# A change to a kernel

A Trainium2 kernel in Tile for eight cores. Each change is traced through the code before it is run; then its result is given, and at the end why.

## The inputs

From the reference program:

~~~python
D_MODEL = 1024
BATCH = 1
SEQ = 512
DEPTH = 1
SSM_WIDTH = 512
SSM_GROUP = 16
SSM_GROUPS = SSM_WIDTH // SSM_GROUP
SSM_STATE = 64
DT_MIN = 0.001
DT_MAX = 0.1
N_HEADS = 8
N_KV_HEADS = 2
HEAD_DIM = 64
Q_PER_KV = N_HEADS // N_KV_HEADS
ATTN_WIDTH = N_HEADS * HEAD_DIM
KV_WIDTH = N_KV_HEADS * HEAD_DIM
WINDOW = 128
BLOCK = 128
SPLITS = (SSM_WIDTH,
          SSM_WIDTH + ATTN_WIDTH,
          SSM_WIDTH + ATTN_WIDTH + KV_WIDTH,
          SSM_WIDTH + ATTN_WIDTH + 2 * KV_WIDTH,
          SSM_WIDTH + ATTN_WIDTH + 2 * KV_WIDTH + D_MODEL)
IN_COLS = SSM_WIDTH + ATTN_WIDTH + 2 * KV_WIDTH + 2 * D_MODEL
N_GROUPS = 4
EXPERTS_PER_GROUP = 4
N_EXPERTS = N_GROUPS * EXPERTS_PER_GROUP
TOP_K = 2
D_EXPERT = 256
EPS = 1e-6
NEG = -1e30
kernel_name = "hybrid_s5_swa_sink_hmoe"
~~~

The reference program's inputs, by name, type and shape, before any split over the cores:

~~~text
x: bfloat16 [1, 512, 1024]
norm_mix: bfloat16 [1, 1024]
w_in: bfloat16 [1, 1024, 3328]
ssm_lam_re: bfloat16 [1, 32, 64]
ssm_lam_im: bfloat16 [1, 32, 64]
ssm_log_dt: bfloat16 [1, 32]
ssm_b_re: bfloat16 [1, 32, 64, 16]
ssm_b_im: bfloat16 [1, 32, 64, 16]
ssm_c_re: bfloat16 [1, 32, 16, 64]
ssm_c_im: bfloat16 [1, 32, 16, 64]
ssm_d: bfloat16 [1, 512]
w_ssm_glu_val: bfloat16 [1, 512, 1024]
w_ssm_glu_gate: bfloat16 [1, 512, 1024]
q_norm: bfloat16 [1, 64]
k_norm: bfloat16 [1, 64]
attn_sinks: bfloat16 [1, 8]
w_attn_up: bfloat16 [1, 512, 1024]
w_out: bfloat16 [1, 1024, 1024]
norm_ffn: bfloat16 [1, 1024]
w_coarse: bfloat16 [1, 1024, 4]
w_fine: bfloat16 [1, 1024, 16]
w_expert_up: bfloat16 [1, 16, 1024, 512]
w_expert_down: bfloat16 [1, 16, 256, 1024]
~~~

## The kernel

This version passes the check below. Parts that the changes do not touch are left out, as marked.

~~~python
import numpy as np
import ml_dtypes
import concourse.bass as bass
from concourse import mybir
F32 = mybir.dt.float32
BF = mybir.dt.bfloat16
ACT = mybir.ActivationFunctionType
ALU = mybir.AluOpType
AX = mybir.AxisListType
ALL = [list(range(8))]
EIGHT = ("core_a", "core_b", "hbm")
EPS = 1e-6
TWO_PI = 6.283185
MAGIC = 12582912.0
def input_shard_spec():
    return {
        "ssm_lam_re": (None, EIGHT, None),
        "ssm_lam_im": (None, EIGHT, None),
        "ssm_log_dt": (None, EIGHT),
        "ssm_b_re": (None, EIGHT, None, None),
        "ssm_b_im": (None, EIGHT, None, None),
        "ssm_c_re": (None, EIGHT, None, None),
# ... lines 23 to 57 left out
def kernel(tc, ins, outs):
    nc = tc.nc
    out = outs[0]
    V, S, G, T, SY = nc.vector, nc.scalar, nc.gpsimd, nc.tensor, nc.sync
# ... lines 62 to 70 left out
    ) as PS:
        def mm(name="mm"):
            return PS.tile([128, 512], F32, name=name, tag="mm", bufs=2)
        def sm(name="sm", dt=F32):
            return PS.tile([128, 512 if dt == F32 else 1024], dt, name=name, tag="sm", bufs=3)
        def gt_(name):
            return PS.tile([128, 512], F32, name=name, tag="gt", bufs=1)
        def yy(name):
            return PS.tile([128, 2, 512], F32, name=name, tag="yy", bufs=1)
        win = ins["w_in"][0].rearrange("(k p) c -> p k c", p=128)
        xt = P.tile([128, 4, 1024], BF, name="xt", tag="xt_pk")
        xr = ins["x"][0].rearrange("(b p) d -> p b d", p=128)
        w1 = P.tile([128, 8, 256], BF, name="w1", tag="w1")
        cst = P.tile([128, 256], F32, name="cst")
        cb = P.tile([128, 512], BF, name="cb")
        nat = P.tile([12, 128], BF, name="nat")
        nat2 = P.tile([10, 128], BF, name="nat2")
        ldt = P.tile([2, 2], BF, name="ldt")
        bri = P.tile([128, 2, 2, 16], BF, name="bri")
        cn = P.tile([32, 2, 128], BF, name="cn")
        dd = P.tile([16, 4], BF, name="dd")
        sinkb = P.tile([128, 1], BF, name="sinkb")
        zsel = P.tile([64, 4, 240], BF, name="zsel")
        S.dma_start(out=cb[:], in_=cbdram[:])
        SY.dma_start(out=xt[:, 0, :], in_=xr[:, 0, :])
        S.dma_start(out=nat[0:8, :], in_=ins["norm_mix"][0].rearrange("(k p) -> k p", p=128))
        for i, n in enumerate(("ssm_lam_re", "ssm_lam_im")):
            S.dma_start(out=nat[8 + 2 * i : 10 + 2 * i, :], in_=ins[n][0].rearrange("(j g) s -> j (g s)", j=2))
        S.dma_start(out=cst[:], in_=cdram[:])
        for i, n in enumerate(("ssm_b_re", "ssm_b_im")):
            S.dma_start(out=bri[:, i], in_=ins[n][0].rearrange("(j g) s h -> (g s) j h", j=2))
        G.dma_start(out=ldt[:], in_=ins["ssm_log_dt"][0].rearrange("(j g) -> g j", j=2))
        for i, n in enumerate(("ssm_c_re", "ssm_c_im")):
            for j in range(2):
                G.dma_start(
                    out=cn[16 * j : 16 * j + 16, i, :].rearrange("h (g s) -> h g s", g=2),
                    in_=ins[n][0, 2 * j : 2 * j + 2].rearrange("g h s -> h g s"),
                )
        V.memset(nat2[:], 0.0)
        offs = (pid * 64 + 512, (pid // 4) * 64 + 1024, (pid // 4) * 64 + 1152, pid * 64)
        for i, o in enumerate(offs):
            SY.dma_start(out=w1[:, :, 64 * i : 64 * i + 64], in_=win[:, :, bass.ds(o, 64)])
        for b in range(1, 4):
            SY.dma_start(out=xt[:, b, :], in_=xr[:, b, :])
        SY.dma_start(out=nat2[0:8, :], in_=ins["norm_ffn"][0].rearrange("(k p) -> k p", p=128))
        SY.dma_start(out=nat2[8:9, 0:64], in_=ins["q_norm"][:, :])
        SY.dma_start(out=nat2[9:10, 0:64], in_=ins["k_norm"][:, :])
        SY.dma_start(out=sinkb[:], in_=ins["attn_sinks"][0:1, 0:1].to_broadcast([128, 1]))
        SY.dma_start(out=dd[:], in_=ins["ssm_d"][0].rearrange("(g h) -> h g", h=16))
        bias = P.tile([128, 256], BF, name="bias")
        gsel = P.tile([64, 3, 128], BF, name="gsel")
        SY.dma_start(out=bias[:], in_=bdram[bass.ds(pid, 1)].rearrange("o p n -> (o p) n"))
        SY.dma_start(out=zsel[:], in_=zdram[:])
        SY.dma_start(out=gsel[:], in_=gdram[bass.ds(pid, 1)].rearrange("o p i n -> (o p) i n"))
        wgs = [P.tile([128, 8, 1024], BF, name=f"wg{i}", tag=f"wg{i}") for i in range(2)]
        for h in range(4):
            SY.dma_start(
                out=wgs[h // 2][:, :, 512 * (h % 2) : 512 * (h % 2) + 512], in_=win[:, :, 1280 + 512 * h : 1792 + 512 * h]
            )
        wz = [P.tile([128, 4, 1024], BF, name=f"wz{i}", tag=f"wz{i}") for i in range(3)]
        for i, n in ((2, "w_attn_up"), (1, "w_ssm_glu_gate"), (0, "w_ssm_glu_val")):
            for r in range(8):
                SY.dma_start(
                    out=wz[i][16 * r : 16 * r + 16],
                    in_=ins[n][0, 64 * r : 64 * r + 64].rearrange("(g h) d -> h g d", h=16),
                )
        wo = P.tile([128, 8, 1024], BF, name="wo")
        for h in range(2):
            SY.dma_start(
                out=wo[:, 4 * h : 4 * h + 4], in_=ins["w_out"][0, 512 * h : 512 * h + 512].rearrange("(k p) d -> p k d", p=128)
            )
        wrb = P.tile([128, 8, 20], BF, name="wrb")
        SY.dma_start(out=wrb[:, :, 0:4], in_=ins["w_coarse"][0].rearrange("(k p) c -> p k c", p=128))
        SY.dma_start(out=wrb[:, :, 4:20], in_=ins["w_fine"][0].rearrange("(k p) c -> p k c", p=128))
        identf = cst[:, 0:128]
        mask8 = cst[:, 128:136]
        csel = cst[:, 136:152]
        tau = cst[:, 152:169]
        cgrid = cst[:, 169:233]
        mhalf = cst[:, 233:249]
        identb = cb[:, 0:128]
        m8e = cb[:, 128:256]
        selq = cb[0:2, 256:384]
        onesb = cb[:, 384:512]
        kz = P.tile([16, 4, 2, 240], BF, name="kz")
        G.memset(kz[:], 0.0)
        pe = [P.tile([128, 2, 256], F32, name=f"pe{i}", tag=f"pe{i}") for i in range(2)]
        G.memset(pe[0][:, 0, 0:128], 0.0)
        ET = mybir.EngineType
        order = tc.manual_schedule(engines={ET.PE, ET.Activation, ET.DVE})
        order.__enter__()
        pn = sm("pn", BF)
        T.transpose(pn[:, 0:12], nat[:], identb[0:12, 0:12])
        prm = P.tile([128, 12], F32, name="prm")
        V.tensor_copy(prm[:], pn[:, 0:12])
        gmix = prm[:, 0:8]
        lamf = prm[:, 8:12].rearrange("p (i j) -> p i j", i=2)
        pdt = mm("pdt")
        T.matmul(pdt[:, 0:2], selq, ldt[:], start=True, stop=True)
        dt = P.tile([128, 2], F32, name="dt")
        S.activation(dt[:], pdt[:, 0:2], ACT.Exp)
        ldv = P.tile([128, 2, 2], F32, name="ldv")
        V.tensor_tensor(ldv[:], lamf, dt[:].unsqueeze(1).to_broadcast([128, 2, 2]), op=ALU.mult)
        vt = P.tile([128, 2], F32, name="vt")
        V.tensor_scalar(vt[:], ldv[:, 1, :], 1.0 / (2 * np.pi), None, op0=ALU.mult)
        mag = P.tile([128, 2, 17], F32, name="mag")
        for j in range(2):
            S.activation(mag[:, j, :], tau, ACT.Exp, scale=ldv[:, 0, j : j + 1])
        v8 = P.tile([128, 2], F32, name="v8")
        v8r = P.tile([128, 2], F32, name="v8r")
        V.tensor_scalar(v8[:], vt[:], 8.0, None, op0=ALU.mult)
        V.tensor_scalar(v8r[:], v8[:], MAGIC, MAGIC, op0=ALU.add, op1=ALU.subtract)
        V.tensor_tensor(v8[:], v8[:], v8r[:], op=ALU.subtract)
        NP = 81
        ph = P.tile([128, 2, 2, NP], F32, name="ph")
        phr = P.tile([128, 2, 2, NP], F32, name="phr")
        sc = P.tile([128, 2, 2, NP], F32, name="sc")
        for j in range(2):
            V.tensor_scalar(ph[:, 0, j, 0:17], tau, vt[:, j : j + 1], None, op0=ALU.mult)
            V.tensor_scalar(ph[:, 0, j, 17:81], cgrid, v8[:, j : j + 1], None, op0=ALU.mult)
        V.tensor_scalar(ph[:, 1], ph[:, 0], 0.25, None, op0=ALU.add)
        V.tensor_scalar(phr[:], ph[:], MAGIC, MAGIC, op0=ALU.add, op1=ALU.subtract)
        V.tensor_tensor(ph[:], ph[:], phr[:], op=ALU.subtract)
        S.activation(sc[:], ph[:], ACT.Sin, scale=TWO_PI)
        xT = P.tile([128, 8, 512], BF, name="xT", tag="xT_e4")
        w1h = P.tile([128, 8, 256], BF, name="w1h", tag="w1h")
        w1l = P.tile([128, 8, 256], BF, name="w1l")
        ssx = P.tile([128, 4], F32, name="ssx")
        junk = P.tile([128, 1024], BF, name="junk")
        def xtr(b):
            bs = slice(128 * b, 128 * b + 128)
            pt = sm("pt", BF)
            for k in range(8):
                T.transpose(pt[:, 128 * k : 128 * k + 128], xt[:, b, 128 * k : 128 * k + 128], identb)
            dst, src = xT[:, :, bs], pt[:].rearrange("p (k n) -> p k n", k=8)
            if b % 2:
                V.tensor_copy(dst, src)
            else:
                S.copy(dst, src)
        def wsplit(ks):
            for k in ks:
                S.activation(w1h[:, k, :], w1[:, k, :], ACT.Copy, scale=gmix[:, k : k + 1])
                V.scalar_tensor_tensor(
                    w1l[:, k, :], w1[:, k, :], gmix[:, k : k + 1], w1h[:, k, :], op0=ALU.mult, op1=ALU.subtract
                )
        def xsq(b):
            S.activation(junk[:], xt[:, b, :], ACT.Square, accum_out=ssx[:, b : b + 1])
        pjt = yy("pj")
        pj = [pjt[:, h] for h in range(2)]
        def proj(b):
            bs = slice(128 * b, 128 * b + 128)
            n = 0
            for w in (w1h, w1l):
                for k in range(8):
                    T.matmul(
                        pj[b // 2][:, 256 * (b % 2) : 256 * (b % 2) + 192],
                        xT[:, k, bs],
                        w[:, k, 0:192],
                        start=(n == 0),
                        stop=(n == 15),
                    )
                    n += 1
        xtr(0)
        pn2 = sm("pn2", BF)
        for i in range(2):
            T.transpose(pn2[:, 32 * i : 32 * i + 32], cn[:, i, :], identb[0:32, 0:32])
        cf = P.tile([128, 2, 2, 16], F32, name="cf")
        nci_t = P.tile([128, 2, 16], F32, name="nci")
        V.tensor_copy(cf[:].rearrange("p a b c -> p (a b c)"), pn2[:, 0:64])
        V.tensor_scalar(nci_t[:], cf[:, 1], -1.0, None, op0=ALU.mult)
        wsplit(range(4))
        lb = P.tile([128, 2, 2, 17], F32, name="lb")
        V.tensor_tensor(lb[:, 0], sc[:, 1, :, 0:17], mag[:], op=ALU.mult)
        V.tensor_tensor(lb[:, 1], sc[:, 0, :, 0:17], mag[:], op=ALU.mult)
        xtr(1)
        wsplit(range(4, 8))
        xtr(2)
        xtr(3)
        proj(0)
        proj(1)
        pn3 = sm("pn3", BF)
        T.transpose(pn3[:, 0:10], nat2[:], identb[0:10, 0:10])
        for b in range(4):
            xsq(b)
        prm2 = P.tile([128, 10], F32, name="prm2")
        V.tensor_copy(prm2[:], pn3[:, 0:10])
        g2 = prm2[:, 0:8]
        sink = P.tile([128, 1], F32, name="sink")
        gq = P.tile([64, 1], F32, name="gq")
        V.tensor_copy(sink[:], sinkb[:])
        V.tensor_scalar(gq[:], prm2[0:64, 8:9], prm2[0:64, 9:10], 0.125, op0=ALU.mult, op1=ALU.mult)
        lr, li = lamf[:, 0, :], lamf[:, 1, :]
        t2 = P.tile([128, 10, 2], F32, name="t2")
        den, nr, bwr, bwi = t2[:, 7], t2[:, 0], t2[:, 8], t2[:, 9]
        V.tensor_scalar(nr, lb[:, 0, :, 1], -1.0, None, op0=ALU.add)
        ni = lb[:, 1, :, 1]
        V.tensor_tensor(t2[:, 1], lr, lr, op=ALU.mult)
        V.tensor_tensor(t2[:, 2], li, li, op=ALU.mult)
        V.tensor_tensor(den, t2[:, 1], t2[:, 2], op=ALU.add)
        V.reciprocal(den, den)
        V.tensor_tensor(t2[:, 1], nr, lr, op=ALU.mult)
        V.tensor_tensor(t2[:, 2], ni, li, op=ALU.mult)
        V.tensor_tensor(t2[:, 3], t2[:, 1], t2[:, 2], op=ALU.add)
        V.tensor_tensor(t2[:, 4], ni, lr, op=ALU.mult)
        V.tensor_tensor(t2[:, 5], nr, li, op=ALU.mult)
        V.tensor_tensor(t2[:, 6], t2[:, 4], t2[:, 5], op=ALU.subtract)
        V.tensor_tensor(bwr, t2[:, 3], den, op=ALU.mult)
        V.tensor_tensor(bwi, t2[:, 6], den, op=ALU.mult)
        lw = P.tile([128, 2, 2, 8], F32, name="lw")
        la = P.tile([128, 2, 2, 8], F32, name="la")
# ... lines 281 to 284 left out
        V.tensor_tensor(la[:, 0], lie, wi_b, op=ALU.mult)
        V.tensor_tensor(lw[:, 0], lw[:, 0], la[:, 0], op=ALU.subtract)
        V.tensor_tensor(lw[:, 1], lre, wi_b, op=ALU.mult)
        V.tensor_tensor(la[:, 1], lie, wr_b, op=ALU.mult)
        V.tensor_tensor(lw[:, 1], lw[:, 1], la[:, 1], op=ALU.add)
        brif = P.tile([128, 2, 2, 16], F32, name="brif")
        G.tensor_copy(brif[:], bri[:])
        qc = P.tile([128, 2, 2, 9, 16], F32, name="qc")
        qct = P.tile([128, 2, 9, 16], F32, name="qct")
        R9 = [128, 2, 9, 16]
        ar = lb[:, 0, :, 0:9].unsqueeze(3).to_broadcast(R9)
        ai = lb[:, 1, :, 0:9].unsqueeze(3).to_broadcast(R9)
        cr = cf[:, 0].unsqueeze(2).to_broadcast(R9)
        ci = cf[:, 1].unsqueeze(2).to_broadcast(R9)
        nci = nci_t[:].unsqueeze(2).to_broadcast(R9)
        G.tensor_tensor(qc[:, 0], ar, cr, op=ALU.mult)
        G.tensor_tensor(qct[:], ai, ci, op=ALU.mult)
        G.tensor_tensor(qc[:, 0], qc[:, 0], qct[:], op=ALU.subtract)
        G.tensor_tensor(qct[:], ai, cr, op=ALU.mult)
        G.tensor_tensor(qc[:, 1], ar, nci, op=ALU.mult)
        G.tensor_tensor(qc[:, 1], qc[:, 1], qct[:], op=ALU.subtract)
        pb = P.tile([128, 2, 2, 8, 16], F32, name="pb")
        pbt = P.tile([128, 2, 8, 16], F32, name="pbt")
        R8 = [128, 2, 8, 16]
        lwr = lw[:, 0].unsqueeze(3).to_broadcast(R8)
        lwi = lw[:, 1].unsqueeze(3).to_broadcast(R8)
        br = brif[:, 0].unsqueeze(2).to_broadcast(R8)
        bi = brif[:, 1].unsqueeze(2).to_broadcast(R8)
        def prep_pb():
            V.tensor_tensor(pb[:, 0], lwr, br, op=ALU.mult)
            V.tensor_tensor(pbt[:], lwi, bi, op=ALU.mult)
            V.tensor_tensor(pb[:, 0], pb[:, 0], pbt[:], op=ALU.subtract)
            V.tensor_tensor(pb[:, 1], lwr, bi, op=ALU.mult)
            V.tensor_tensor(pbt[:], lwi, br, op=ALU.mult)
            V.tensor_tensor(pb[:, 1], pb[:, 1], pbt[:], op=ALU.add)
        qch = P.tile([128, 2, 2, 9, 16], BF, name="qch")
        qcl = P.tile([128, 2, 2, 9, 16], BF, name="qcl")
        pbh7 = P.tile([128, 2, 2, 16], BF, name="pbh7")
        pbl7 = P.tile([128, 2, 2, 16], BF, name="pbl7")
        def prep_hl():
            S.copy(qch[:], qc[:])
            G.tensor_tensor(qcl[:], qc[:], qch[:], op=ALU.subtract)
            V.tensor_copy(pbh7[:], pb[:, :, :, 7, :])
            V.tensor_tensor(pbl7[:], pb[:, :, :, 7, :], pbh7[:], op=ALU.subtract)
        msx = P.tile([128, 4], F32, name="msx")
        epm = P.tile([128, 4], F32, name="epm")
        rx = P.tile([128, 4], F32, name="rx")
        V.tensor_scalar(msx[:], ssx[:], 1.0 / 1024, EPS, op0=ALU.mult, op1=ALU.add)
        V.tensor_scalar(epm[:], msx[:], EPS, None, op0=ALU.mult)
        G.tensor_tensor(rx[:], msx[:], mhalf[:, 0:4], op=ALU.pow)
        mt = P.tile([128, 4, 2, 128], BF, name="mt")
        kzf = P.tile([16, 4, 128], F32, name="kzf")
        ddf = P.tile([16, 4], F32, name="ddf")
        G.tensor_copy(ddf[:], dd[:])
        def prep_k():
            kp = [gt_("kp0"), mm("kp1")]
            for j in range(2):
                for q in range(2):
                    hp = slice(64 * q, 64 * q + 64)
                    n = 0
                    for i in range(2):
                        for a, c in ((pbh7, qch), (pbh7, qcl), (pbl7, qch)):
                            T.matmul(
                                kp[q][0:16, 128 * j : 128 * j + 128],
                                a[hp, i, j, :],
                                c[hp, i, j, 0:8, :].rearrange("p a b -> p (a b)"),
                                start=(n == 0),
                                stop=(n == 5),
                            )
                            n += 1
            kq = kzf[:].rearrange("p (j q) n -> p q j n", q=2)
            for q in range(2):
                S.copy(kq[:, q], kp[q][0:16, 0:256].rearrange("p (j n) -> p j n", j=2))
            for g in range(4):
                V.scalar_tensor_tensor(
                    kzf[:, g, 0:16], identf[0:16, 0:16], ddf[:, g : g + 1], kzf[:, g, 0:16], op0=ALU.mult, op1=ALU.add
                )
            S.copy(kz[:, :, 0, 112:240], kzf[:])
            G.tensor_tensor(kz[:, :, 1, 112:240], kzf[:], kz[:, :, 0, 112:240], op=ALU.subtract)
            for t in range(8):
                G.dma_start(out=mt[16 * t : 16 * t + 16], in_=kz[:, :, :, 112 - 16 * t : 240 - 16 * t])
        pbTh = P.tile([128, 4, 128], BF, name="pbTh")
        pbTl = P.tile([128, 4, 128], BF, name="pbTl")
        def prep_pbT():
            pp = sm("pp")
            for i in range(2):
                for j in range(2):
                    c0 = 128 * (2 * i + j)
                    T.transpose(pp[:, c0 : c0 + 128], pb[:, i, j].rearrange("p a b -> p (a b)"), identf)
            ppv = pp[:].rearrange("p (a n) -> p a n", a=4)
            S.copy(pbTh[:], ppv)
            V.tensor_tensor(pbTl[:], ppv, pbTh[:], op=ALU.subtract)
        decay = P.tile([128, 2, 2, 64], F32, name="decay")
        def prep_decay():
            for i in range(2):
                G.tensor_copy(decay[:, i], mag[:, :, 8:9].to_broadcast([128, 2, 64]))
            G.memset(decay[:, :, :, 0:1], 0.0)
        crr = P.tile([128, 4, 16], F32, name="crr")
        crh = P.tile([128, 4, 16], BF, name="crh")
        crl = P.tile([128, 4, 16], BF, name="crl")
        r128 = P.tile([128, 64], F32, name="r128")
        rown = P.tile([128, 64], F32, name="rown")
        mown = P.tile([128, 128], BF, name="mown")
        def prep_r():
            V.tensor_tensor(
                crr[:],
                csel.unsqueeze(1).to_broadcast([128, 4, 16]),
                rx[:].unsqueeze(2).to_broadcast([128, 4, 16]),
                op=ALU.mult,
            )
            V.tensor_copy(crh[:], crr[:])
            V.tensor_tensor(crl[:], crr[:], crh[:], op=ALU.subtract)
            G.tensor_copy(mown[:], mask8[:, bass.ds(pid, 1)].to_broadcast([128, 128]))
            pr = sm("pr")
            for c0, m in ((0, m8e), (64, mown[:])):
                for b in range(4):
                    o = pr[:, c0 + 16 * b : c0 + 16 * b + 16]
                    T.matmul(o, m, crh[:, b, :], start=True, stop=False)
                    T.matmul(o, m, crl[:, b, :], start=False, stop=True)
            V.tensor_copy(r128[:], pr[:, 0:64])
            V.tensor_copy(rown[:], pr[:, 64:128])
        qT = P.tile([64, 512], F32, name="qT")
        kT = P.tile([64, 512], F32, name="kT")
        vv = P.tile([128, 4, 64], F32, name="vv")
        ysend = P.tile([64, 8, 2, 64], BF, name="ysend")
        H = [dict() for _ in range(2)]
        def at_stats(h):
            d = H[h]
            p3 = pj[h].rearrange("p (b n) -> p b n", b=2)
            d["p3"] = p3
            sq = W.tile([128, 2, 128], F32, name="sq")
            S.activation(sq[:], p3[:, :, 0:128], ACT.Square)
            ss = P.tile([128, 2, 2], F32, name=f"ss{h}")
            V.tensor_reduce(
                ss[:].rearrange("p b i -> p (b i)"),
                sq[:].rearrange("p b (i n) -> p (b i) n", i=2),
                axis=AX.X,
                op=ALU.add,
            )
            V.scalar_tensor_tensor(
                ss[:],
                ss[:],
                1.0 / 64,
                epm[:, 2 * h : 2 * h + 2].unsqueeze(2).to_broadcast([128, 2, 2]),
                op0=ALU.mult,
                op1=ALU.add,
            )
            rs = P.tile([128, 2, 2], F32, name=f"rs{h}")
            G.tensor_tensor(
                rs[:].rearrange("p b i -> p (b i)"), ss[:].rearrange("p b i -> p (b i)"), mhalf[:, 0:4], op=ALU.pow
            )
            d["rs"] = rs
        def at_qk(h):
            d = H[h]
            rs, p3 = d["rs"], d["p3"]
            qk = W.tile([128, 2, 2, 64], F32, name="qk")
            V.tensor_tensor(
                qk[:],
                p3[:, :, 0:128].rearrange("p b (i n) -> p b i n", i=2),
                rs[:].unsqueeze(3).to_broadcast([128, 2, 2, 64]),
                op=ALU.mult,
            )
            pq = sm("pq")
            for j in range(2):
                T.transpose(pq[:, 128 * j : 128 * j + 128], qk[:, j].rearrange("p i n -> p (i n)"), identf)
            hs = slice(256 * h, 256 * h + 256)
            S.activation(qT[:, hs], pq[0:64, 0:256], ACT.Copy, scale=gq[:])
            V.tensor_copy(kT[:, hs], pq[64:128, 0:256])
        def at_score(h):
            d = H[h]
            s2 = sm("s2")
            for j in range(2):
                b = 2 * h + j
                lo = 0 if b else 128
                o = s2[:, 256 * j + lo : 256 * j + 256]
                T.matmul(o, identb, bias[:, lo:256], start=True, stop=False)
                T.matmul(o, qT[:, 128 * b : 128 * b + 128], kT[:, 128 * b - 128 + lo : 128 * b + 128], start=False, stop=True)
            d["s2"] = s2
        def at_soft(h):
            d = H[h]
            s2 = d["s2"]
            rxb = rx[:, 2 * h : 2 * h + 2].unsqueeze(2)
            V.tensor_tensor(
                vv[:, 2 * h : 2 * h + 2, :], d["p3"][:, :, 128:192], rxb.to_broadcast([128, 2, 64]), op=ALU.mult
            )
            mx = P.tile([128, 5, 2], F32, name=f"mx{h}")
            if h:
                V.tensor_reduce(mx[:, 0], s2[:].rearrange("p (b n) -> p b n", b=2), axis=AX.X, op=ALU.max)
            else:
                V.tensor_reduce(mx[:, 0, 0:1], s2[:, 128:256], axis=AX.X, op=ALU.max)
                V.tensor_reduce(mx[:, 0, 1:2], s2[:, 256:512], axis=AX.X, op=ALU.max)
            V.tensor_scalar(mx[:, 1], mx[:, 0], sink[:], -1.0, op0=ALU.max, op1=ALU.mult)
            for j in range(2):
                lo = 0 if 2 * h + j else 128
                S.activation(
                    pe[h][:, j, lo:256],
                    s2[:, 256 * j + lo : 256 * j + 256],
                    ACT.Exp,
                    bias=mx[:, 1, j : j + 1],
                    accum_out=mx[:, 2, j : j + 1],
                )
            S.activation(mx[:, 3], mx[:, 1], ACT.Exp, bias=sink[:])
            V.tensor_tensor(mx[:, 2], mx[:, 2], mx[:, 3], op=ALU.add)
            V.reciprocal(mx[:, 4], mx[:, 2])
            V.tensor_tensor(pe[h][:], pe[h][:], mx[:, 4].unsqueeze(2).to_broadcast([128, 2, 256]), op=ALU.mult)
        def at_pv(h):
            pp2 = sm("pp2")
            lo = 0 if h else 1
            pT = W.tile([128, 4, 128], F32, name="pT", tag="usx")
            for j in range(lo, 4):
                T.transpose(
                    pp2[:, 128 * j : 128 * j + 128], pe[h][:, j // 2, 128 * (j % 2) : 128 * (j % 2) + 128], identf
                )
            S.copy(pT[:, lo:4].rearrange("p a n -> p (a n)"), pp2[:, 128 * lo : 512])
            yp = sm("yp")
            for j in range(2):
                b = 2 * h + j
                l0 = 0 if b else 1
                for i in range(l0, 2):
                    T.matmul(
                        yp[0:64, 128 * j : 128 * j + 128], vv[:, b - 1 + i, :], pT[:, 2 * j + i, :], start=(i == l0), stop=(i == 1)
                    )
            src = yp[0:64, 0:256].rearrange("p (c t) -> p t c", t=8)
            cs = slice(32 * h, 32 * h + 32)
            S.copy(ysend[:, :, 0, cs], src)
            V.tensor_tensor(ysend[:, :, 1, cs], src, ysend[:, :, 0, cs], op=ALU.subtract)
        uhl = P.tile([64, 8, 2, 64], BF, name="uhl")
        uu = P.tile([128, 4, 64], F32, name="uu")
        uuh = P.tile([128, 4, 64], BF, name="uuh")
        uul = P.tile([128, 4, 64], BF, name="uul")
        D = {}
        def s5_u():
            src = pu[0:64, :].rearrange("p (c t) -> p t c", t=8)
            S.copy(uhl[:, :, 0, :], src)
            V.tensor_tensor(uhl[:, :, 1, :], src, uhl[:, :, 0, :], op=ALU.subtract)
        def s5_sel():
            us = mm("us")
            for g in range(4):
                for t in range(8):
                    for l in range(2):
                        T.matmul(
                            us[:, 64 * g : 64 * g + 64],
                            zsel[:, g, 112 - 16 * t : 240 - 16 * t],
                            uhl[:, t, l, :],
                            start=(t == 0 and l == 0),
                            stop=(t == 7 and l == 1),
                        )
            u4 = us[:, 0:256].rearrange("p (g c) -> p g c", g=4)
            V.tensor_tensor(uu[:], u4, r128[:].unsqueeze(1).to_broadcast([128, 4, 64]), op=ALU.mult)
            S.copy(uuh[:], uu[:])
            V.tensor_tensor(uul[:], uu[:], uuh[:], op=ALU.subtract)
        def s5_p():
            pin = mm("pin")
            pin4 = pin[:, 0:256].rearrange("p (i j c) -> p i j c", i=2, j=2)
            for q in range(2):
                for i in range(2):
                    for j in range(2):
                        for n, (a, u) in enumerate(((pbTh, uuh), (pbTh, uul), (pbTl, uuh))):
                            T.matmul(
                                pin4[64 * q : 64 * q + 64, i, j, :],
                                a[:, 2 * i + j, 64 * q : 64 * q + 64],
                                u[:, 2 * j + q, :],
                                start=(n == 0),
                                stop=(n == 2),
                            )
            D["pin4"] = pin4
        sth = P.tile([128, 2, 2, 64], BF, name="sth")
        stl = P.tile([128, 2, 2, 64], BF, name="stl")
        def s5_scan():
            pin4 = D["pin4"]
            cosb = sc[:, 1, :, 17:81].unsqueeze(1).to_broadcast([128, 2, 2, 64])
            sinb = sc[:, 0, :, 17:81].unsqueeze(1).to_broadcast([128, 2, 2, 64])
            ra = P.tile([128, 2, 2, 64], F32, name="ra")
            rb_ = P.tile([128, 2, 2, 64], F32, name="rb_")
            rot = P.tile([128, 2, 2, 64], F32, name="rot")
            scn = P.tile([128, 2, 2, 64], F32, name="scn")
            st = P.tile([128, 2, 2, 64], F32, name="st")
            V.tensor_tensor(ra[:], pin4, cosb, op=ALU.mult)
            V.tensor_tensor(rb_[:], pin4, sinb, op=ALU.mult)
            V.tensor_tensor(rot[:, 0], ra[:, 0], rb_[:, 1], op=ALU.add)
            V.tensor_tensor(rot[:, 1], ra[:, 1], rb_[:, 0], op=ALU.subtract)
            fl = lambda a: a[:].rearrange("p a b c -> p (a b c)")
            V.tensor_tensor_scan(fl(scn), fl(decay), fl(rot), 0.0, op0=ALU.mult, op1=ALU.add)
            V.tensor_tensor(ra[:], scn[:], cosb, op=ALU.mult)
            V.tensor_tensor(rb_[:], scn[:], sinb, op=ALU.mult)
            V.tensor_tensor(st[:, 0], ra[:, 0], rb_[:, 1], op=ALU.subtract)
            V.tensor_tensor(st[:, 1], ra[:, 1], rb_[:, 0], op=ALU.add)
            S.copy(sth[:], st[:])
            V.tensor_tensor(stl[:], st[:], sth[:], op=ALU.subtract)
        y2 = P.tile([128, 2, 128], F32, name="y2")
        z2 = P.tile([128, 2, 128], F32, name="z2")
        zsend = P.tile([128, 4, 2, 64], BF, name="zsend")
        def s5_out():
            yps = yy("yps")
            for q in range(2):
                hp = slice(64 * q, 64 * q + 64)
                for j in range(2):
                    g = 2 * j + q
                    o = yps[:, q, 64 * j : 64 * j + 64]
                    o1 = yps[:, q, 64 * j + 1 : 64 * j + 64]
                    for n, (l, u) in enumerate(((0, uuh), (0, uul), (1, uuh))):
                        T.matmul(o, mt[:, g, l, :], u[:, g, :], start=(n == 0), stop=False)
                    for i in range(2):
                        for n, (a, s) in enumerate(((qch, sth), (qch, stl), (qcl, sth))):
                            T.matmul(
                                o1,
                                a[hp, i, j, 1:9, :].rearrange("p a b -> p (a b)"),
                                s[hp, i, j, 0:63],
                                start=False,
                                stop=(i == 1 and n == 2),
                            )
            D["yps"] = yps
        def s5_gelu():
            ys = D["yps"][:, :, 0:128]
            S.activation(y2[:], ys, ACT.Square)
            V.tensor_scalar(y2[:], y2[:], 0.044715, 1.0, op0=ALU.mult, op1=ALU.add)
            V.tensor_tensor(y2[:], y2[:], ys, op=ALU.mult)
            S.activation(y2[:], y2[:], ACT.Tanh, scale=0.7978845608028654)
            V.scalar_tensor_tensor(z2[:], y2[:], 1.0, ys, op0=ALU.add, op1=ALU.mult)
            zv = zsend[:].rearrange("p (j q) l c -> p q j l c", q=2)
            for q in range(2):
                z3 = z2[:, q].rearrange("p (j c) -> p j c", j=2)
                S.copy(zv[:, q, :, 0, :], z3)
                V.tensor_tensor(zv[:, q, :, 1, :], z3, zv[:, q, :, 0, :], op=ALU.subtract)
        xo = P.tile([128, 8, 64], BF, name="xo")
        xg = P.tile([128, 8, 64], F32, name="xg")
        xgs = P.tile([128, 8, 2, 64], BF, name="xgs", tag="xgs")
        gates = P.tile([128, 2, 8, 64], F32, name="gates", tag="w1h")
        def own_x():
            G.tensor_copy(
                xo[:].unsqueeze(3), xT[:].rearrange("p k (c t) -> p k c t", t=8)[:, :, :, bass.ds(pid, 1)]
            )
            G.tensor_tensor(xg[:], xo[:], gmix.unsqueeze(2).to_broadcast([128, 8, 64]), op=ALU.mult)
            S.copy(xgs[:, :, 0, :], xg[:])
            G.tensor_tensor(xgs[:, :, 1, :], xg[:], xgs[:, :, 0, :], op=ALU.subtract)
        def chan(ps, w, src, n):
            for m in range(4):
                for k in range(n):
                    for l in range(2):
                        T.matmul(
                            ps[:, 64 * m : 64 * m + 64],
                            w[:, k, 128 * m : 128 * m + 128],
                            src[:, k, l, :],
                            start=(k == 0 and l == 0),
                            stop=(k == n - 1 and l == 1),
                        )
        def gate_mm(i, half):
            pg = gt_("pg")
            chan(pg, wgs[i][:, :, 512 * half : 512 * half + 512], xgs, 8)
            gv = gates[:, i, 4 * half : 4 * half + 4, :]
            V.tensor_tensor(
                gv,
                pg[:, 0:256].rearrange("p (m n) -> p m n", m=4),
                rown[:].unsqueeze(1).to_broadcast([128, 4, 64]),
                op=ALU.mult,
            )
            S.activation(gv, gv, ACT.Tanh, scale=0.5)
            c = 0.125 if i == 0 else 0.5
            G.tensor_scalar(gv, gv, c, c, op0=ALU.mult, op1=ALU.add)
        pu = mm("pu")
        def uproj(w, first):
            for k in range(8):
                T.matmul(pu[0:64, :], w[:, k, 192:256], xT[:, k, :], start=(first and k == 0), stop=(not first and k == 7))
        at_stats(0)
        proj(2)
        prep_pb()
        proj(3)
        uproj(w1h, True)
        at_qk(0)
        uproj(w1l, False)
        at_score(0)
        prep_r()
        at_stats(1)
        s5_u()
        prep_pbT()
        prep_hl()
        at_soft(0)
        s5_sel()
        at_qk(1)
        prep_k()
        at_score(1)
        at_pv(0)
        s5_p()
        at_soft(1)
        prep_decay()
        own_x()
        gate_mm(0, 0)
        s5_scan()
        at_pv(1)
        s5_out()
        s5_gelu()
        gate_mm(0, 1)
        gate_mm(1, 0)
        gate_mm(1, 1)
        wup = P.tile([128, 2, 8, 512], BF, name="wup", tag="wg0")
        wdn_t = P.tile([128, 4, 2, 1024], BF, name="wdn", tag="wg1")
        wdn = wdn_t[:, 0:2]
        for e in range(2):
            SY.dma_start(out=wup[:, e], in_=ins["w_expert_up"][0, e].rearrange("(k p) f -> p k f", p=128))
        for e in range(2):
            SY.dma_start(out=wdn[:, e], in_=ins["w_expert_down"][0, e].rearrange("(k p) d -> p k d", p=128))
        zr = P.tile([128, 4, 2, 64], BF, name="zr")
        yr = P.tile([128, 4, 2, 64], BF, name="yr")
        with tc.collective(replica_groups=ALL, shared_outs=[zr[:], yr[:]], sems=2) as cc:
            inc = cc.remote_dma_broadcast_einops(
                yr[:].rearrange("p g l c -> p g (l c)"),
                ysend[:].rearrange("p t l c -> p t (l c)"),
                remote_sem=cc.sems[0],
                rearrange="R (g h) S m -> S (R h) g m",
                sizes=dict(g=4, h=16),
            )
            cc.wait_inc(cc.sems[0], inc, acquire=[yr[:]])
            inc = cc.remote_dma_broadcast_einops(
                zr[:].rearrange("p g l c -> p (g l c)"),
                zsend[:].rearrange("p g l c -> p (g l c)"),
                remote_sem=cc.sems[1],
                rearrange="R (S h) m -> S (R h) m",
                sizes=dict(h=16),
            )
            cc.wait_inc(cc.sems[1], inc, acquire=[zr[:]])
        brn = P.tile([128, 3, 8, 64], F32, name="brn")
        ms = P.tile([128, 8, 2, 64], BF, name="ms", tag="xgs")
        for i, src in ((2, yr), (1, zr), (0, zr)):
            for half in range(2):
                pw = mm("pw")
                chan(pw, wz[i][:, :, 512 * half : 512 * half + 512], src, 4)
                p4 = pw[:, 0:256].rearrange("p (m n) -> p m n", m=4)
                hs = slice(4 * half, 4 * half + 4)
                bv = brn[:, i, hs, :]
                if i == 2:
                    V.tensor_tensor(bv, p4, gates[:, 1, hs, :], op=ALU.mult)
                elif i == 1:
                    S.activation(bv, p4, ACT.Tanh, scale=0.25)
                    V.scalar_tensor_tensor(bv, bv, 1.0, gates[:, 0, hs, :], op0=ALU.add, op1=ALU.mult)
                else:
                    V.tensor_tensor(bv, p4, brn[:, 1, hs, :], op=ALU.mult)
                    V.tensor_tensor(bv, bv, brn[:, 2, hs, :], op=ALU.add)
                    S.copy(ms[:, hs, 0, :], bv)
                    V.tensor_tensor(ms[:, hs, 1, :], bv, ms[:, hs, 0, :], op=ALU.subtract)
        wrh = P.tile([128, 8, 2, 20], BF, name="wrh")
        wrf = P.tile([128, 8, 20], F32, name="wrf")
        G.tensor_tensor(wrf[:], wrb[:], g2.unsqueeze(2).to_broadcast([128, 8, 20]), op=ALU.mult)
        G.tensor_copy(wrh[:, :, 0, :], wrf[:])
        G.tensor_tensor(wrh[:, :, 1, :], wrf[:], wrh[:, :, 0, :], op=ALU.subtract)
        x2 = P.tile([128, 8, 64], F32, name="x2", tag="pe0")
        x2h = P.tile([128, 8, 64], BF, name="x2h")
        x2l = P.tile([128, 8, 64], BF, name="x2l")
        xq = P.tile([128, 8, 64], BF, name="xq")
        x2g = P.tile([128, 8, 64], BF, name="x2g")
        for half in range(2):
            px = mm("px")
            for ks in ((0, 1, 2, 3), (4, 5, 6, 7)) if half == 0 else (range(8),):
                for m in range(4):
                    for k in ks:
                        for l in range(2):
# ... lines 740 to 746 left out
                            )
            hs = slice(4 * half, 4 * half + 4)
            xv = x2[:, hs, :]
            V.tensor_tensor(xv, px[:, 0:256].rearrange("p (m n) -> p m n", m=4), xo[:, hs, :], op=ALU.add)
            V.tensor_tensor(x2g[:, hs, :], xv, g2[:, hs].unsqueeze(2).to_broadcast([128, 4, 64]), op=ALU.mult)
            S.copy(x2h[:, hs, :], xv)
            S.activation(xq[:, hs, :], xv, ACT.Square)
            V.tensor_tensor(x2l[:, hs, :], xv, x2h[:, hs, :], op=ALU.subtract)
        h2 = P.tile([128, 2, 8, 4, 64], BF, name="h2", tag="wz2")
        with tc.collective(replica_groups=ALL, shared_outs=[h2[:]], sems=2) as cc:
# ... lines 757 to 766 left out
        for k in range(8):
            T.matmul(lq[0:64, 0:1], xq[:, k, :], onesb[:, 0:1], start=(k == 0), stop=(k == 7))
            T.matmul(
                lp[0:64, 0:40], x2h[:, k, :], wrh[:, k].rearrange("p l n -> p (l n)"), start=(k == 0), stop=False
            )
            T.matmul(lp[0:64, 0:20], x2l[:, k, :], wrh[:, k, 0, :], start=False, stop=(k == 7))
        r2 = P.tile([64, 1], F32, name="r2")
        r2m = P.tile([64, 1], F32, name="r2m")
        V.tensor_scalar(r2m[:], lq[0:64, 0:1], 1.0 / 1024, EPS, op0=ALU.mult, op1=ALU.add)
        G.tensor_tensor(r2[:], r2m[:], mhalf[0:64, 0:1], op=ALU.pow)
        lg = P.tile([64, 20], F32, name="lg")
        V.tensor_copy(lg[:], lp[0:64, 20:40])
        V.tensor_tensor(lg[:], lp[0:64, 0:20], lg[:], op=ALU.add)
        V.tensor_scalar(lg[:], lg[:], r2[:], None, op0=ALU.mult)
        cl = lg[:, 0:4]
        rt = P.tile([64, 8], F32, name="rt")
        cmax, csum, gp, m1, m2, ed, w1s, w2s = (rt[:, i : i + 1] for i in range(8))
        oh = P.tile([64, 4], F32, name="oh")
        ce = P.tile([64, 4], F32, name="ce")
        V.tensor_reduce(cmax, cl, axis=AX.X, op=ALU.max)
        V.tensor_scalar(oh[:], cl, cmax, None, op0=ALU.is_equal)
        V.tensor_scalar(ce[:], cl, cmax, None, op0=ALU.subtract)
        S.activation(ce[:], ce[:], ACT.Exp, accum_out=csum)
        fs4 = P.tile([64, 4, 4], F32, name="fs4")
        V.tensor_tensor(
# ... lines 792 to 796 left out
        fsel = P.tile([64, 4], F32, name="fsel")
        V.tensor_reduce(fsel[:], fs4[:], axis=AX.X, op=ALU.add)
        eq1 = P.tile([64, 4], F32, name="eq1")
        eq2 = P.tile([64, 4], F32, name="eq2")
        f2 = P.tile([64, 4], F32, name="f2")
        V.tensor_reduce(m1, fsel[:], axis=AX.X, op=ALU.max)
        V.tensor_scalar(eq1[:], fsel[:], m1, None, op0=ALU.is_equal)
        V.scalar_tensor_tensor(f2[:], eq1[:], -1e30, fsel[:], op0=ALU.mult, op1=ALU.add)
        V.tensor_reduce(m2, f2[:], axis=AX.X, op=ALU.max)
        V.tensor_tensor(ed, m2, m1, op=ALU.subtract)
        S.activation(ed, ed, ACT.Exp)
        V.tensor_scalar(eq2[:], f2[:], m2, None, op0=ALU.is_equal)
        V.reciprocal(gp, csum)
        V.tensor_scalar(gp, gp, r2[:], 0.5, op0=ALU.mult, op1=ALU.mult)
        V.tensor_scalar(w1s, ed, 1.0, None, op0=ALU.add)
        V.reciprocal(w1s, w1s)
        V.tensor_tensor(w1s, w1s, gp, op=ALU.mult)
        V.tensor_tensor(w2s, w1s, ed, op=ALU.mult)
        V.tensor_scalar(eq2[:], eq2[:], w2s, None, op0=ALU.mult)
        V.scalar_tensor_tensor(eq1[:], eq1[:], w1s, eq2[:], op0=ALU.mult, op1=ALU.add)
        gt = P.tile([64, 17], F32, name="gt")
        V.tensor_copy(gt[:, 0:1], r2[:])
# ... lines 819 to 824 left out
        ghl = P.tile([64, 64], BF, name="ghl")
        G.memset(ghl[:], 0.0)
        V.tensor_copy(ghl[:, 0:17], gt[:])
        V.tensor_tensor(ghl[:, 32:49], gt[:], ghl[:, 0:17], op=ALU.subtract)
        act = P.tile([128, 2, 2, 4, 8, 16], BF, name="act", tag="w1")
        sb3 = P.tile([128, 3, 512], F32, name="sb3")
        x2t = P.tile([128, 2, 256], F32, name="x2t", tag="pe1")
        gsend = P.tile([64, 64], BF, name="gsend")
        gall = P.tile([64, 8, 64], BF, name="gall")
        ef = [(e, f) for e in range(2) for f in range(2)]
        pgu = {}
        def up(e, f, i, dst):
            pgu[e, f, i] = dst
            c0 = 256 * i + 128 * f
            for k in range(8):
                T.matmul(
                    dst.rearrange("p (r n) -> p r n", r=8),
                    wup[:, e, k, c0 : c0 + 128],
                    h2[:, k // 4, :, k % 4, :],
                    start=(k == 0),
                    stop=(k == 7),
                )
        def evac(e, f):
            pg_, pu_ = pgu[e, f, 0], pgu[e, f, 1]
            gsx = W.tile([128, 512], F32, name="gsx")
            thx = W.tile([128, 512], F32, name="thx")
            usx = W.tile([128, 512], F32, name="usx", tag="usx")
            V.tensor_tensor(gsx[:], pg_, sb3[:, 0, :], op=ALU.mult)
            S.activation(thx[:], gsx[:], ACT.Tanh, scale=0.5)
            V.tensor_tensor(usx[:], pu_, sb3[:, 1 + e, :], op=ALU.mult)
            V.scalar_tensor_tensor(thx[:], thx[:], 1.0, gsx[:], op0=ALU.add, op1=ALU.mult)
            av = act[:, e, f].rearrange("q b s p -> q s b p")
            eng = V if (e, f) == (1, 1) else G
            v4 = lambda a: a[:].rearrange("q (s b p) -> q s b p", s=8, b=4)
            eng.tensor_tensor(av, v4(thx), v4(usx), op=ALU.mult)
        ptr = gt_("ptr")
        for k in range(8):
            x, y, kk = k // 4, (k // 2) % 2, k % 2
            T.transpose(ptr[64 * y : 64 * y + 64, 256 * x + 128 * kk : 256 * x + 128 * kk + 128], x2[:, k, :], identf)
        S.copy(x2t[:].rearrange("p x n -> p (x n)"), ptr[:])
        pair = yy("pgu")
        up(0, 0, 0, pair[:, 0])
        pgt = sm("pgt", BF)
        T.transpose(pgt[0:64, 0:64], ghl[:], identb[0:64, 0:64])
        V.tensor_copy(gsend[:], pgt[0:64, 0:64])
        up(0, 0, 1, pair[:, 1])
        with tc.collective(replica_groups=ALL, shared_outs=[gall[:]], sems=1, stream=1) as cc:
            inc = cc.remote_dma_broadcast_einops(gall[:], gsend[:], remote_sem=cc.sems[0], repeat="R p n -> S p R n")
            cc.wait_inc(cc.sems[0], inc, acquire=[gall[:]])
        up(0, 1, 0, mm("pga")[:])
        for i in range(3):
            pb3 = sm("pb3")
            T.matmul(pb3[:], gsel[:, i, :], gall[:].rearrange("p r n -> p (r n)"), start=True, stop=True)
            S.copy(sb3[:, i, :], pb3[:])
        evac(0, 0)
# ... lines 880 to 888 left out
        pk = P.tile([128, 4, 1024], BF, name="pk", tag="xt_pk")
        e4 = P.tile([128, 2, 8, 256], BF, name="e4", tag="xT_e4")
        fin = P.tile([128, 2, 256], BF, name="fin")
        fo = P.tile([128, 2, 8, 256], BF, name="fo", tag="wz2")
        nb = [0]
        def down(x, b):
            xs = slice(512 * x, 512 * x + 512)
            pd = sm("pd")
            for n, (e, f) in enumerate(ef):
                T.matmul(
                    pd[:],
                    act[:, e, f, b].rearrange("q s p -> q (s p)"),
                    wdn[:, e, f, xs],
                    start=(n == 0),
                    stop=(n == 3),
# ... lines 904 to 908 left out
        def swap(x):
            with tc.collective(replica_groups=ALL, shared_outs=[e4[:, x]], sems=1, stream=2 + x) as cc:
                inc = 0
                for y in range(2):
                    inc += cc.remote_dma_broadcast_einops(
                        e4[64 * y : 64 * y + 64, x],
                        pk[:, :, 512 * x + 256 * y : 512 * x + 256 * y + 256],
                        remote_sem=cc.sems[0],
                        rearrange="R (S p) b d -> S (b p) R d",
                        sizes=dict(S=8, p=16),
                    )
                cc.wait_inc(cc.sems[0], inc, acquire=[e4[:, x]])
        def total(x):
            pf = gt_("pf")
            for r in range(8):
                T.matmul(pf[:, 0:256], identb, e4[:, x, r, :], start=(r == 0), stop=(r == 7))
            V.tensor_tensor(fin[:, x, :], pf[:, 0:256], x2t[:, x, :], op=ALU.add)
            with tc.collective(replica_groups=ALL, shared_outs=[fo[:, x]], sems=1, stream=4 + x) as cc:
                inc = cc.remote_dma_broadcast_einops(
                    fo[:, x], fin[:, x, :], remote_sem=cc.sems[0], repeat="R p n -> S p R n"
                )
                cc.wait_inc(cc.sems[0], inc, acquire=[fo[:, x]])
# ... lines 931 to 945 left out
~~~

## The check

Each version is built for the chip and then run in the instruction-level simulator with its race detector on. The run must end, and the outputs must be finite and agree with the reference within bounds. A version can fail by a data race, a semaphore race, a deadlock, NaN or inf, wrong values, a read of memory that it has not written, or a refusal by the build. The simulator fills memory that was never written with NaN and refuses most reads of bytes that still belong to an earlier tile. Tile gives a tile its slot at its first write; tiles of one tag take their slots in the order in which the code first writes them, while other ready work may be reordered; a deadlock over slots is found when the kernel is built. The race detector takes semaphore waits and drains, with what follows from them, as order. Queue order serves between TensorE's matmuls and transposes, except in the row-tile case below; on another engine it does not order a compute instruction's write after an earlier compute instruction's read, whatever the distance. It also counts as data races, when nothing orders them, two engines on one PSUM bank and 32-partition quadrant, reads included; two matmuls from different row tiles of one tiling mode into one bank and quadrant; and two Pool instructions in which different Q7 cores both read or both write the same 16 partitions, the cores being counted from each operand's start partition. A wait on an engine's compute instruction covers its earlier compute instructions. Most reads of SBUF or PSUM bytes last written under another tensor's name are refused, padding included.

## Change 1, to the kernel above

~~~diff
--- before.py
+++ after.py
@@ -156,9 +156,9 @@
         G.memset(kz[:], 0.0)
         pe = [P.tile([128, 2, 256], F32, name=f"pe{i}", tag=f"pe{i}") for i in range(2)]
         G.memset(pe[0][:, 0, 0:128], 0.0)
-        ET = mybir.EngineType
-        order = tc.manual_schedule(engines={ET.PE, ET.Activation, ET.DVE})
-        order.__enter__()
+        warm = P.tile([128, 1], F32, name="warm")
+        V.memset(warm[:], 0.0)
+        S.activation(warm[:], warm[:], ACT.Exp)
         pn = sm("pn", BF)
         T.transpose(pn[:, 0:12], nat[:], identb[0:12, 0:12])
         prm = P.tile([128, 12], F32, name="prm")
@@ -196,7 +196,7 @@
         w1h = P.tile([128, 8, 256], BF, name="w1h", tag="w1h")
         w1l = P.tile([128, 8, 256], BF, name="w1l")
         ssx = P.tile([128, 4], F32, name="ssx")
-        junk = P.tile([128, 1024], BF, name="junk")
+        gd = P.tile([128, 4, 128], F32, name="gd")
         def xtr(b):
             bs = slice(128 * b, 128 * b + 128)
             pt = sm("pt", BF)
@@ -214,7 +214,11 @@
                     w1l[:, k, :], w1[:, k, :], gmix[:, k : k + 1], w1h[:, k, :], op0=ALU.mult, op1=ALU.subtract
                 )
         def xsq(b):
-            S.activation(junk[:], xt[:, b, :], ACT.Square, accum_out=ssx[:, b : b + 1])
+            bs = slice(128 * b, 128 * b + 128)
+            gr = gt_("gr")
+            for k in range(8):
+                T.matmul(gr[:, 0:128], xT[:, k, bs], xT[:, k, bs], start=(k == 0), stop=(k == 7))
+            V.tensor_tensor(gd[:, b, :], gr[:, 0:128], identf, op=ALU.mult)
         pjt = yy("pj")
         pj = [pjt[:, h] for h in range(2)]
         def proj(b):
@@ -230,7 +234,11 @@
                         stop=(n == 15),
                     )
                     n += 1
-        xtr(0)
+        wsplit(range(8))
+        for b in range(4):
+            xtr(b)
+        proj(0)
+        proj(1)
         pn2 = sm("pn2", BF)
         for i in range(2):
             T.transpose(pn2[:, 32 * i : 32 * i + 32], cn[:, i, :], identb[0:32, 0:32])
@@ -238,20 +246,14 @@
         nci_t = P.tile([128, 2, 16], F32, name="nci")
         V.tensor_copy(cf[:].rearrange("p a b c -> p (a b c)"), pn2[:, 0:64])
         V.tensor_scalar(nci_t[:], cf[:, 1], -1.0, None, op0=ALU.mult)
-        wsplit(range(4))
         lb = P.tile([128, 2, 2, 17], F32, name="lb")
         V.tensor_tensor(lb[:, 0], sc[:, 1, :, 0:17], mag[:], op=ALU.mult)
         V.tensor_tensor(lb[:, 1], sc[:, 0, :, 0:17], mag[:], op=ALU.mult)
-        xtr(1)
-        wsplit(range(4, 8))
-        xtr(2)
-        xtr(3)
-        proj(0)
-        proj(1)
         pn3 = sm("pn3", BF)
         T.transpose(pn3[:, 0:10], nat2[:], identb[0:10, 0:10])
         for b in range(4):
             xsq(b)
+        V.tensor_reduce(ssx[:], gd[:], axis=AX.X, op=ALU.add)
         prm2 = P.tile([128, 10], F32, name="prm2")
         V.tensor_copy(prm2[:], pn3[:, 0:10])
         g2 = prm2[:, 0:8]
@@ -646,36 +648,36 @@
             for k in range(8):
                 T.matmul(pu[0:64, :], w[:, k, 192:256], xT[:, k, :], start=(first and k == 0), stop=(not first and k == 7))
         at_stats(0)
+        at_qk(0)
         proj(2)
+        proj(3)
+        at_score(0)
+        uproj(w1h, True)
+        uproj(w1l, False)
+        s5_u()
+        at_stats(1)
+        at_soft(0)
+        prep_r()
+        at_qk(1)
+        at_score(1)
+        s5_sel()
+        at_pv(0)
+        at_soft(1)
         prep_pb()
-        proj(3)
-        uproj(w1h, True)
-        at_qk(0)
-        uproj(w1l, False)
-        at_score(0)
-        prep_r()
-        at_stats(1)
-        s5_u()
         prep_pbT()
+        s5_p()
+        at_pv(1)
+        s5_scan()
         prep_hl()
-        at_soft(0)
-        s5_sel()
-        at_qk(1)
         prep_k()
-        at_score(1)
-        at_pv(0)
-        s5_p()
-        at_soft(1)
         prep_decay()
-        own_x()
-        gate_mm(0, 0)
-        s5_scan()
-        at_pv(1)
         s5_out()
         s5_gelu()
-        gate_mm(0, 1)
+        own_x()
         gate_mm(1, 0)
         gate_mm(1, 1)
+        gate_mm(0, 0)
+        gate_mm(0, 1)
         wup = P.tile([128, 2, 8, 512], BF, name="wup", tag="wg0")
         wdn_t = P.tile([128, 4, 2, 1024], BF, name="wdn", tag="wg1")
         wdn = wdn_t[:, 0:2]
@@ -857,6 +859,8 @@
             eng = V if (e, f) == (1, 1) else G
             v4 = lambda a: a[:].rearrange("q (s b p) -> q s b p", s=8, b=4)
             eng.tensor_tensor(av, v4(thx), v4(usx), op=ALU.mult)
+        order = tc.manual_schedule(engines={mybir.EngineType.PE})
+        order.__enter__()
         ptr = gt_("ptr")
         for k in range(8):
             x, y, kk = k // 4, (k // 2) % 2, k % 2
~~~

### Trace

1. The diff, in its order.
 - Hunk 1 removes the manual schedule over PE, Activation and DVE, and adds `warm` ([128,1] F32) with a Vector memset and an in-place ScalarE Exp.
 - Hunk 2 replaces `junk` ([128,1024] BF) with `gd` ([128,4,128] F32).
 - Hunk 3 rewrites `xsq(b)`: a Gram matmul of `xT` into `gr` (tag "gt", one slot), then a Vector multiply by `identf` into `gd`.
 - Hunks 4 and 5 move `wsplit`, `xtr`, `proj(0)` and `proj(1)` ahead of `pn2`, and add a `tensor_reduce` of `gd` into `ssx`.
 - Hunk 6 permutes the phase calls from `at_stats(0)` to the gates (tags sm, mm, gt, yy; buffers `pb`, `decay`, `sth`, `mt`, `gates`).
 - Hunk 7 enters a PE-only manual schedule before `ptr`.

2. `warm`: `V.memset(warm[:], 0.0)` writes all 128 partitions before `S.activation(warm[:], warm[:], ACT.Exp)` reads them. The ScalarE read follows a Vector write of the same tile, so Tile puts a semaphore there. The value is exp(0)=1 and nothing reads it.

3. `gd` space: 4·128·4 = 2048 bytes per partition against 1024·2 = 2048 for `junk`. The only growth is `warm`, 4 bytes before padding. No printed line still names `junk`.

4. Does the new `xsq` give the same sums? For b=0, `bs` is 0:128; trip k=0 has start=True and k=7 has stop=True. Both operands are [128,128] BF in SBUF, and the output is 128 fp32 columns of one bank. Entry (p,n) is the sum over 1024 features of x[p]·x[n], so the diagonal is the row's sum of squares. `V.tensor_tensor(gd[:, b, :], gr[:, 0:128], identf, ...)` has one PSUM input and one SBUF input, which is legal. Reducing [128,4,128] along X gives [128,4], the shape of `ssx`, with token on partition and block on column as before. At b=3, `bs` is 384:512, inside `xT`. All four `xtr` calls precede it, and the reduce follows the four writes of `gd`. The numbers agree.

5. Can `gr` block on its single slot? The order in "gt" begins gr, gr, gr, gr, kp0, then four `pg`. Each `gr` is read once, by the Vector multiply, before the next is written. No later tile of the tag is needed for that read. The slot keeps moving.

6. `wsplit(range(8))` now comes first: it reads `gmix`, which is `prm[:, 0:8]`, written by `V.tensor_copy(prm[:], ...)` above, and `w1`, loaded by DMA. `proj(0)` reads `w1h`, `w1l` and `xT`, all written in code before it. `cf`, `nci_t` and `lb` still precede the GpSimd `qc` work. No reader was overtaken here.

7. Slots of "sm" (3) over the permuted phases, by first write: pq(0), s2(0), pr, pq(1), s2(1), pp2(0), yp(0), pp, pp2(1), yp(1). When `at_pv(0)` writes pp2 and yp, s2(1) is still held until `at_soft(1)`: pp2 is copied out before yp is written, so of these at most two are live at once, in three slots. s2(0) was consumed by `at_soft(0)`, which sits before `prep_r` in the new order. Then `at_soft(1)` frees s2(1) before `pp`. No cycle.

8. Slots of "mm" (2): pdt, pu, us, pin, kp1. `pu` is read by `s5_u` before `us` is written, and `us` is read inside `s5_sel`. `pin` is held to `s5_scan`, with kp1 after that. At most two are live. "yy" holds `pjt` until the `vv` read in `at_soft(1)`, and `yps` is written after it in `s5_out`. This also closes.

9. `pj` halves: proj(0) and proj(1) fill columns 0:192 and 256:448 of one bank, each beginning with start=True. The Trainium skill's PSUM page says that first flag clears the bank's written-bits but keeps the data, so finishing block 0 before block 1 is right. Two matmuls on one bank of the tile keep queue order. proj(2) and proj(3) use the second bank, so moving `at_qk(0)` ahead of them touches nothing they write.

10. Producers against consumers in the permuted list, by code order:
 - `r128` and `rown`: written by `prep_r`, read by `s5_sel` and the gates later. In order.
 - `uhl`: written by `s5_u`, read by `s5_sel`. In order.
 - `pb`: `prep_pb`, then `prep_pbT`, then `prep_hl`. In order.
 - `pbTh`, `pbTl`, `uuh`, `uul`: all written before `s5_p`.
 - `qch`, `qcl`, `pbh7`, `pbl7`: `prep_hl` before `prep_k` and `s5_out`.
 - `mt`: `prep_k` before `s5_out`.
 - `xgs`: `own_x` before all four `gate_mm` calls, whose permutation only changes which disjoint part of `gates` is filled first.
 - `decay`: needs its own step.

11. Is `decay` written before its reader? The reader is in `s5_scan`: `V.tensor_tensor_scan(fl(scn), fl(decay), fl(rot), 0.0, op0=ALU.mult, op1=ALU.add)`, over 2·2·64 = 256 elements per partition. Its writers are only in `prep_decay`: `G.tensor_copy(decay[:, i], mag[:, :, 8:9]...)` for i=0 and 1, and `G.memset(decay[:, :, :, 0:1], 0.0)`. Before the change the calls ran `prep_decay()`, `own_x()`, `gate_mm(0, 0)`, `s5_scan()`. After it they run `s5_p()`, `at_pv(1)`, `s5_scan()`, `prep_hl()`, `prep_k()`, `prep_decay()`.

12. Could reordering by Tile rescue it? Dependencies come from the access history in traced order. At the scan's trace the history of `decay` holds no write, so no wait on GpSimd is made for it. The later copies become writes after that read, and are ordered behind the scan. The `P.tile(...)` line writes nothing, and a tile takes its slot only at first write, so the scan reads a tile with neither contents nor a slot. No other printed line writes `decay`; the earlier GpSimd memsets cover `kz` and `pe[0]`. The fault does not depend on timing.

13. Its form: all 256 elements are read unwritten. If memory were reached, the bytes would be NaN fill or another tile's, and would run on through `scn`, `st`, `sth` and `s5_out`. The refused or unwritten read is met before any value reaches an output.

14. Hunk 7: the PE-only order is entered at `ptr`; its exit lies in lines left out, so nothing is concluded from it.

15. Weighing: steps 2 to 9 close, and the remaining dependencies in step 10 hold. Step 11 is certain on every schedule: the scan consumes `decay` before anything fills it. The forecast is a read of memory never written. NaN in the state path, or a build stop over the tile without a slot, are the less likely ways for the same fault to be reported.

Verdict before the run: it reads memory that it has not written, or goes out of bounds (chance of passing: 3 in 100).

### Result

The version read memory that it had not written, or went out of bounds.

~~~text
concourse.bass_interp.WorkerFailure: Worker process crashed during simulation: 1 (exit code 1), 2 (exit code 1), 3 (exit code 1), 4 (exit code 1), 5 (exit code 1), 6 (exit code 1), 7 (exit code 1), 8 (exit code 1)
Worker 1 raised RuntimeError: Attempt to read data for sbuf tensor decay_434 (id: 72) accessed memory that's uninitialized
(The other workers' errors are in this exception's `raised`, and on stderr.)
~~~

## Trying a fix

Step 11 found this fault: the message's `decay_434` is the tile `decay`, which the scan reads unwritten; Worker 1 shows it. The repair must trace `prep_decay()` before `s5_scan()`. Directly before is enough, since `mag` is ready, and the other phases keep their new order.

~~~diff
--- before.py
+++ after.py
@@ -668,8 +668,8 @@
         s5_p()
         at_pv(1)
+        prep_decay()
         s5_scan()
         prep_hl()
         prep_k()
-        prep_decay()
         s5_out()
         s5_gelu()
~~~

The two copies and the memset now fill all 256 elements of `decay` per partition before the scan is traced, so the scan waits for GpSimd. The moved call touches no PSUM tag and adds no tile or bytes. The remaining risk is a second fault behind the first: a race, now that PE, Activation and DVE are unpinned until `ptr`. The printed dependencies and slots close, so passing is likely. Chance of passing: 85 in 100.

The patched version was refused by the build.

~~~text
(Matmult: I-1576)Source Kernel "test_kernel:timed_kernel"File "kernel.py",line 867 [INTERNAL_ERROR] [NCC_IBIR151] PSUM partition on transpose matrix multiplication outputs must be 0, got partition 64 instead! - Please open a support ticket at https:/issues/new. You may also be able to obtain more information using the 'XLA_IR_DEBUG' and 'XLA_HLO_DEBUG' environment variables.
~~~

### A second try, on top of the first

The run no longer names `decay`; the first cause stands, and a refusal by the build now shows. The hunk headers put line 867 at `T.transpose(ptr[64 * y : 64 * y + 64, ...], x2[:, k, :], identf)`. For k = 2, 3, 6 and 7, `y` is 1, so the output starts at partition 64, where the message wants 0. Every other printed transpose writes from partition 0. The change did not write this line, and the starting kernel passes with it; its nearest change is `order.__enter__()` just above, but the printed lines do not show why the refusal appears only now. This repair fills partitions 64 to 127 of `ptr` without a transpose. An ordinary matmul against `identf` gives the same product there.

~~~diff
--- before.py
+++ after.py
@@ -865,5 +865,11 @@
         for k in range(8):
             x, y, kk = k // 4, (k // 2) % 2, k % 2
-            T.transpose(ptr[64 * y : 64 * y + 64, 256 * x + 128 * kk : 256 * x + 128 * kk + 128], x2[:, k, :], identf)
+            T.matmul(
+                ptr[64 * y : 64 * y + 64, 256 * x + 128 * kk : 256 * x + 128 * kk + 128],
+                x2[:, k, :],
+                identf,
+                start=True,
+                stop=True,
+            )
         S.copy(x2t[:].rearrange("p x n -> p (x n)"), ptr[:])
         pair = yy("pgu")
~~~

Each matmul contracts 128 features against the identity and writes 64 partitions by 128 columns, as the transpose did. All eight are whole groups on disjoint outputs, so a start flag that clears the bank's bits harms none. `s5_p` already writes matmul outputs at partition 64. The risks are rounding of the fp32 product, another refusal of the fp32 form at partition 64, and whatever set the refusal off, which stays unexplained. Passing is somewhat likelier than not. Chance of passing: 68 in 100.

The patched version passed the check.

The run confirms that both patches together pass the check; nothing was run on a chip. It does not explain why the starting kernel passed with its transpose at partition 64, nor show that the matmul's values equal the transpose's bit for bit. The first patch cures the unwritten read, and the second replaces the transposes of the form that the build refused. Only the place of `prep_decay()` in the change's order is given up. "DVE are unpinned until `ptr`" is false: hunk 7 pins PE alone there.

## Why change 1 failed

The rule: Tile derives waits from the accesses already traced, in the order in which Python calls the helpers. A write traced after a read can only be ordered behind it. Before the change, `prep_decay()` was called ahead of `s5_scan()`, and that protected the same scan line. With the call put back there, the writes precede the read and the wait follows.

The second refusal has another cause: its message asks that a transpose's output start at partition 0. A plain matmul against `identf` may write from partition 64, and computes the same product. The printed lines do not show what spared the starting kernel.

A chip, not run, would most likely be harmed by the first fault: the scan would multiply the state by whatever bytes lie in `decay`, giving wrong states, and nothing shown here names an error that would report it. The second is a stop of the build, so no program would reach a chip.

The trace in hindsight. The forecast was right, by the real cause. Steps 11 and 12 decided it, by listing the writers of `decay` against the new call order.

Step 12 says the scan reads "a tile with neither contents nor a slot": the simulator reached a named SBUF tensor, so in the run it had memory and lacked only contents.

The result settles the doubt left in steps 13 and 15: the read was refused, before NaN and without a build stop.

Step 9 takes block 0 to finish before block 1: the change had removed the manual PE order there, but two matmuls on one bank of the tile keep queue order, as that step says. The patched version keeps these lines and passed, so no fault showed there. Step 14 rightly left the unseen exit open, but no step looked at the transposes below `ptr`, where the build's refusal came.

To carry over. When a change permutes calls to helper functions that share tiles, list, for each read that a moved call may have changed places with, the writes whose values it needs, including those of a helper on another engine, and check that they are still called first; Tile makes a read wait only for writes already traced.
